# A change to a kernel

A Trainium2 kernel in raw Bass. Each change is traced through the code before it is run; then its result is given, and at the end why.

## The inputs

From the reference program:

~~~python
D_MODEL = 1024
BATCH = 1
SEQ = 256
DEPTH = 2
HEAD_DIM = 64
HEADS_PER_GROUP = 4
GROUP_WIDTH = HEADS_PER_GROUP * HEAD_DIM
N_MIXERS = 4
D_MIX = N_MIXERS * GROUP_WIDTH
MLA_Q_RANK = 192
MLA_KV_RANK = 128
MLA_NOPE_DIM = HEAD_DIM
MLA_ROPE_DIM = 32
MLA_V_DIM = HEAD_DIM
ROPE_THETA = 10000.0
Q_BLOCK = 128
MOBA_BLOCK = 256
MOBA_TOPK = 3
MOBA_Q_CHUNK = 32
CONV_WIDTH = 31
NUM_BUCKETS = 32
MAX_DISTANCE = 1024
NORM_EPS = 1e-6
COLS_MLA = MLA_Q_RANK + MLA_KV_RANK + MLA_ROPE_DIM
COLS_SB = 3 * GROUP_WIDTH
COLS_MOBA = 3 * GROUP_WIDTH
COLS_CONV = 2 * GROUP_WIDTH
COLS_GATE = D_MIX
D_IN_PROJ = COLS_MLA + COLS_SB + COLS_MOBA + COLS_CONV + COLS_GATE
SPLITS = [COLS_MLA, COLS_MLA + COLS_SB, COLS_MLA + COLS_SB + COLS_MOBA,
          COLS_MLA + COLS_SB + COLS_MOBA + COLS_CONV]
CHUNK = 64
N_MIXERS_2 = 2
GLA_HEADS = 4
GLA_DK = D_MODEL // 2
GLA_DV = D_MODEL
GLA_DK_HEAD = GLA_DK // GLA_HEADS
GLA_DV_HEAD = GLA_DV // GLA_HEADS
GLA_GATE_RANK = 16
MAX_REL = 128
def setup_inputs(seed=0):
    out = dict(first_inputs(seed))
    for name, value in second_inputs(seed + 1).items():
        if name != "x":
            out[name + "_2"] = value
    return out
def setup_inputs(seed=0):
    import zlib
    import numpy as np
    out = dict(_drawn_inputs(seed))
    spreads = {}
    factors = {'mla_q_norm_g': 5.222,
     'mla_kv_norm_g': 2.984,
     'conv_ln_b': 3.386,
     'gla_b_gk_2': 7.111,
     'gla_g_norm_2': 23.59,
     'att_b_in_2': 7.52,
     'att_rel_bias_2': 5.903}
    for name, (base, spread) in spreads.items():
        noise = np.random.default_rng([zlib.crc32(name.encode()), seed]).standard_normal(out[name].shape)
        drawn = base * np.exp(spread * noise) if base else spread * noise
        out[name] = __import__('jax').numpy.asarray(drawn.astype(out[name].dtype))
    for name, factor in factors.items():
        out[name] = (out[name] * factor).astype(out[name].dtype)
    return out
~~~

## The kernel

This version passes the check below. Parts that the changes do not touch are left out, as marked.

~~~python
from contextlib import ExitStack
import math
import concourse.bass as bass
from concourse import mybir
import numpy as np
F32 = mybir.dt.float32
U32 = mybir.dt.uint32
I32 = mybir.dt.int32
ALU = mybir.AluOpType
ACT = mybir.ActivationFunctionType
P = 128
S = 256
NT = S // P
D = 1024
KC = D // P
DEPTH = 2
# ... lines 17 to 21 left out
MLA_IN = QR + KVR + RD
# ... lines 23 to 25 left out
GW = H * HD
# ... lines 27 to 29 left out
UNIT = 2048
SLOTS = 6
# ... lines 32 to 50 left out
GLA = 512
# ... lines 52 to 60 left out
NG = 16 + AG
N_GLA = DEPTH * U1
# ... lines 63 to 65 left out
SEVEN = GROUPS - 1
GW_AT = [w + w // 2 for w in range(12)] + [NG - 4 + w for w in range(4)]
GA_AT = [3 * a + 2 for a in range(6)] + [18 + a for a in range(AG - 6)]
ADA_1 = [N_GLA + n for n in GA_AT] + [N_FF0 + 3 + 3 * g for g in range(SEVEN - 1)] + [N_FF0 + 2 + 3 * (SEVEN - 1)]
# ... lines 70 to 74 left out
        self.sem, self.per = sem, per
    def at(self, layer, k):
        return layer * self.per + k if self.per else k
class Chain:
    def __init__(self, eng, sem):
        self.eng, self.sem, self.n = eng, sem, 0
    def do(self, ins):
        ins.then_inc(self.sem, 1)
        self.n += 1
    def pass_waits(self):
        self.eng.sem_inc(self.sem, 1)
        self.n += 1
    def sync(self, back=0):
        self.eng.wait_ge(self.sem, self.n - back)
def build(nc, x, units, cols, small, post_g, consts, onehot, rel_bias, ccol, crow_in, colb_in, ada_rows,
          ln_rows, low_in, gk_in, att_line, v_row, out):
    with ExitStack() as ctx:
        def sb(name, shape, dt=F32):
            return ctx.enter_context(nc.sbuf_tensor(name, shape, dt))
        def sem(name):
            return ctx.enter_context(nc.semaphore(name))
# ... lines 96 to 99 left out
        G, A = bank[:4], bank[4:]
# ... lines 101 to 108 left out
        raw = sb("raw", [P, SLOTS, UNIT])
        xt = sb("xt", [P, NT, D])
        xs = sb("xs", [P, NT, D])
        hT = sb("hT", [P, KC, S])
        gateT = sb("gateT", [P, KC, S])
# ... lines 114 to 154 left out
        arena = sb("arena", [P, ARENA])
# ... lines 156 to 198 left out
        ytmp = view2(NT, D)
# ... lines 200 to 202 left out
        state = view3(3, H, S)
        la, las = (state[:, i].rearrange("p h s -> p (h s)").rearrange("p (t d) -> p t d", t=NT) for i in range(2))
        cum = state[:, 2]
        epos, eneg, eend = view3(H, S), view3(H, S), view3(H, S)
        qf, qb, kf, kb, ke = (view3(H, S) for _ in range(5))
        ken = view3(NT, H, P)
        vg = yT.rearrange("p k s -> p (k s)").rearrange("p (t d) -> p t d", t=NT)
# ... lines 210 to 219 left out
        tsum = view4(4, 4, P)
# ... lines 221 to 226 left out
        used = [sem(f"used{i}") for i in range(SLOTS)]
# ... lines 228 to 232 left out
        act_step, dve_step = sem("act_step"), sem("dve_step")
        ones_ready, rr_psum, rr_ready, cact_ready = sem("ones_ready"), sem("rr_psum"), sem("rr_ready"), sem("cact_ready")
        crow_landed, crow_tanh = sem("crow_landed"), sem("crow_tanh")
        x_new = event("x_new", 2)
# ... lines 237 to 280 left out
        y_part, eps_ready = sem("y_part"), sem("eps_ready")
        var_ready, root_ready = event("var_ready", NT), event("root_ready", NT)
        us_act, us_dve = event("us_act", 3 * KC // 2), event("us_dve", KC // 2)
# ... lines 284 to 290 stand in the diff
            "og_psum", "og_sq", "og_ready", "ogp_ready", "yg_ready"))
        relu_ready, hid_ready = event("relu_ready", 3), event("hid_ready", GROUPS + 1)
        hsum_ready, wsum_ready, seven_ready = event("hsum_ready", SEVEN), event("wsum_ready", SEVEN), event("seven_ready", 1)
        up_half, prod_ready = event("up_half", SEVEN - 1), event("prod_ready", 2 * (SEVEN - 1))
        tsum_ready, usum_ready = event("tsum_ready", 1), event("usum_ready", SEVEN - 1)
# ... lines 296 to 298 left out
        wsum_last = gateT[:].rearrange("p a b -> p (a b)").rearrange("p (i n) -> p i n", i=4)
        usum = [b[:].rearrange("p a b -> p (a b)").rearrange("p (i k n) -> p i k n", i=4, k=4) for b in (ytmp, gateT)]
        SB = G + A[1:4]
        OUT_PARTS = ((0, slice(0, D)), (1, slice(0, 512)), (1, slice(512, D)))
# ... lines 303 to 308 stand in the diff
            eng.wait_ge(used[n % SLOTS], turns + n // SLOTS + 1)
        def wait_output(eng, l, t):
            if t == 0:
# ... lines 312 to 317 left out
        def _(sp):
# ... lines 319 to 322 left out
            for s in range(SLOTS):
                sp.dma_start(raw[:, s, :], units[s, :, :]).then_inc(landed[s], 16)
# ... lines 325 to 328 left out
            with sp.Fori(1, N_UNITS // SLOTS) as i:
                for s in range(SLOTS):
                    sp.wait_ge(used[s], i)
                    sp.dma_start(raw[:, s, :], units[i * SLOTS + s, :, :]).then_inc(landed[s], 16)
            for i, (t, c) in enumerate(OUT_PARTS):
                sp.wait_ge(xu_ready.sem, xu_ready.at(3, i + 1))
                sp.dma_start(out[0, t * P:(t + 1) * P, c], xt[:, t, c]).then_inc(y_out, 16)
# ... lines 336 to 341 stand in the diff
            pool.memset(relb[:], 1.0).then_inc(ones_ready, 1)
            for l in range(DEPTH):
                pool.dma_start(pre[:, l, :], cols[l, :, C_PRE:C_PRE + KC]).then_inc(pre_in, 16)
            def layer_vectors(l):
                if l > 0:
                    pool.wait_ge(x_new.sem, x_new.at(l, 2))
                pool.dma_start(col[:], cols[l, :, :]).then_inc(layer_in.sem, 16)
                pool.dma_start(sm[:], small[l, :, :]).then_inc(layer_in.sem, 16)
                pool.dma_start(gb[:], post_g[l, :, :].to_broadcast([P, D])).then_inc(layer_in.sem, 16)
# ... lines 351 to 354 left out
            pool.dma_start(crow[:], crow_in.to_broadcast([P, D])).then_inc(crow_landed, 16)
# ... lines 356 to 364 left out
            for l in range(1, DEPTH):
                layer_vectors(l)
            pool.wait_ge(x_new.sem, 2 * DEPTH + 2)
            pool.dma_start(gate_row[:].rearrange("p r d -> p (r d)"), ada_rows[:, 0:3 * D].to_broadcast([P, 3 * D])).then_inc(row_in, 16)
# ... lines 369 to 374 stand in the diff
            norm_rows(1)
            pool.wait_ge(xn_ready.sem, xn_ready.at(0, 2))
            pool.dma_start(gate_row[:, 0, :], ada_rows[:, 3 * D:].to_broadcast([P, D])).then_inc(row_in, 16)
            pool.dma_start(vrow[:], v_row.to_broadcast([P, D])).then_inc(line2_in, 16)
# ... lines 379 to 401 left out
        def _(act):
# ... lines 403 to 410 left out
            def head_copy(h0, j, banks, again=False):
# ... lines 412 to 415 left out
                act.activation(probsT[:, b, :], banks[b][:, 0:384], ACT.Copy).then_inc(pt_ready.sem, 1)
            act.wait_ge(ccol_in, 16)
            act.activation(cact[:], cact[:], ACT.Silu).then_inc(cact_ready, 1)
            act.preload_act_table_set("sqrt_and_others")
            act.wait_ge(eps_ready, 2)
            def x_square(l, t):
                act.wait_ge(x_new.sem, x_new.at(l, t + 1))
# ... lines 423 to 442 left out
            act.wait_ge(pre_in, 16 * DEPTH)
            layer_input(0, 0)
            for l in range(DEPTH):
# ... lines 446 to 449 left out
                for t in range(NT):
                    act.activation(mu[:, t, :], A[t][:, 0:MLA_IN], ACT.Copy).then_inc(mu_ready.sem, 1)
# ... lines 452 to 465 left out
                act.activation(qkB[:, 0], G[2][:], ACT.Copy, scale=HD_SCALE).then_inc(qk_ready.sem, 1)
                act.wait_ge(cnp_ready.sem, cnp_ready.at(l, 1))
                act.activation(cT[:, 0, :], A[2][:, 0:S], ACT.Copy, scale=col[:, C_QG:C_QG + 1]).then_inc(ct_ready.sem, 1)
                act.activation(cT[:, 2, :], A[2][:, S:2 * S], ACT.Copy, scale=col[:, C_KVG:C_KVG + 1]).then_inc(ct_ready.sem, 1)
# ... lines 470 to 472 left out
                act.activation(qkB[:, 1], G[3][:], ACT.Copy).then_inc(qk_ready.sem, 1)
                act.wait_ge(up_ready.sem, up_ready.at(l, 1))
                for t in range(NT):
                    act.activation(qn[:, t].rearrange("p h d -> p (h d)"), A[t][:, 0:H * QD], ACT.Copy).then_inc(upc_ready.sem, 1)
                act.wait_ge(up_ready.sem, up_ready.at(l, 2))
                for t in range(NT):
                    kv = A[2 + t][:].rearrange("p (h d) -> p h d", h=H)
                    act.activation(kn[:, t, :, 0:HD], kv[:, :, 0:HD], ACT.Copy).then_inc(upc_ready.sem, 1)
                    act.activation(va[:, t], kv[:, :, HD:], ACT.Copy).then_inc(upc_ready.sem, 1)
                wait_used(act, T1 * l, U_V1)
                for t in range(NT):
                    act.activation(vBC[:, t, :], G[t][:], ACT.Copy).then_inc(v_ready.sem, 1)
# ... lines 485 to 493 left out
                act.activation(qkC[:, 0], G[0][:], ACT.Copy, scale=HD_SCALE).then_inc(qk_ready.sem, 1)
                wait_used(act, T1 * l, U_CK)
                act.activation(qkC[:, 1], G[1][:], ACT.Copy).then_inc(qk_ready.sem, 1)
                for i, (dst, h0, b) in enumerate(((qT, 0, A[2]), (qT, 2, A[3]), (kT, 0, A[1]), (kT, 2, A[2]))):
                    act.wait_ge(qkp_ready.sem, qkp_ready.at(l, i + 1))
                    act.activation(dst[0:QD, h0:h0 + 2, :], b[0:QD, :], ACT.Copy).then_inc(qkT_ready.sem, 1)
# ... lines 500 to 547 left out
            def relu_groups(n0, per):
# ... lines 549 to 551 left out
                for g in range(1, SEVEN):
# ... lines 553 to 555 left out
                    act.activation(prod[:, 0:4].rearrange("p i n -> p (i n)"), A[0][:], ACT.Copy).then_inc(prod_ready.sem, 1)
                    wait_used(act, 0, n0 + 1 + step * (g - 1))
                    act.activation(prod[:, 4:7].rearrange("p i n -> p (i n)"), A[0][:, 0:3 * P], ACT.Copy).then_inc(prod_ready.sem, 1)
# ... lines 559 to 569 left out
            act.activation(low[0:16, :], A[1][0:16, 0:S], ACT.Copy).then_inc(low_ready, 1)
# ... lines 571 to 577 left out
            act.wait_ge(cump_ready, 1)
            for g in range(2):
                act.activation(cum[:, 2 * g:2 * g + 2, :], A[g][:], ACT.Copy).then_inc(cum_ready, 1)
            act.wait_ge(cum_ready, 2)
            act.activation(epos[:], cum[:], ACT.Exp).then_inc(decay_ready, 1)
            act.activation(eneg[:], cum[:], ACT.Exp, scale=-1.0).then_inc(decay_ready, 1)
            for h in range(H):
                for c in range(S // CHUNK):
# ... lines 586 to 603 stand in the diff
            for t in range(NT):
                act.wait_ge(og_psum, t + 1)
                for h in range(H):
                    act.activation(ytmp[:, t, h * S:(h + 1) * S], A[2 * t + h // 2][:, (h % 2) * S:(h % 2 + 1) * S],
                                   ACT.Square, accum_out=ss[:, 4 * t + h:4 * t + h + 1]).then_inc(og_sq, 1)
            gates(2)
# ... lines 610 to 642 left out
        def _(dve):
# ... lines 644 to 658 left out
            def row_unit(n, before, i, dst):
                wait_landed(dve, 0, n)
                for c in range(2):
# ... lines 662 to 672 left out
                    else:
                        ins.then_inc(used[n % SLOTS], 1)
            def column_unit(n, dst):
                wait_landed(dve, 0, n)
                ch.pass_waits()
                for c in range(2):
# ... lines 679 to 683 left out
                    else:
                        ins.then_inc(used[n % SLOTS], 1)
# ... lines 686 to 741 left out
            def coefficients(lay):
                wait_used(dve, 0, (U1 + A_AT[A1 - 1], ADA_1[19])[lay])
# ... lines 744 to 761 left out
                dve.sem_inc(coef_ready.sem, 1)
# ... lines 763 to 771 left out
            def x_scale(l, t):
                dve.wait_ge(ss_ready.sem, ss_ready.at(l, t + 1))
                root_of(t, ssx)
                dve.tensor_scalar(xs[:, t, :], xt[:, t, :], rst[:, t:t + 1], None, ALU.mult).then_inc(xs_ready.sem, 1)
            def y_norm(l, t):
# ... lines 777 to 781 left out
                dve.scalar_tensor_tensor(xt[:, t, :], xs[:, t, :], rst[:, t:t + 1], xt[:, t, :], ALU.mult,
                                         ALU.add).then_inc(x_new.sem, 1)
            dve.memset(xg[:, :, 0:TAPS - 1], 0.0).then_inc(x_new.sem, 2)
# ... lines 785 to 787 left out
            dve.wait_ge(pre_in, 16 * DEPTH)
            for l in range(DEPTH):
# ... lines 790 to 812 left out
                for i, op in enumerate((ALU.subtract, ALU.add)):
                    dve.tensor_tensor(kn[:, :, :, HD + 16 * i:HD + 16 * (i + 1)],
                                      tmp[2 * i].unsqueeze(2).to_broadcast([P, NT, H, 16]),
                                      tmp[2 * i + 1].unsqueeze(2).to_broadcast([P, NT, H, 16]), op).then_inc(rope_ready.sem, 1)
# ... lines 817 to 846 left out
                for i in range(3):
# ... lines 848 to 850 left out
                    dve.tensor_tensor(v, v, keep.unsqueeze(1).to_broadcast([P, nh, P]), ALU.mult).then_inc(nl_ready.sem, 1)
# ... lines 852 to 859 left out
                def gate(g):
# ... lines 861 to 863 left out
                    if g < 3:
                        dve.scalar_tensor_tensor(gateT[:, c, :], th[:], 1.0, x, ALU.add, ALU.mult).then_inc(silu_ready.sem, 1)
                    else:
                        ch.do(dve.tensor_scalar(th[:], th[:], 0.5, 0.5, ALU.mult, ALU.add))
                        ch.sync()
                        dve.tensor_tensor(gateT[:, c, :], th[:], x, ALU.mult).then_inc(silu_ready.sem, 1)
# ... lines 870 to 881 left out
                for v in (v0, v1):
                    dve.tensor_tensor(v, v, keep.unsqueeze(1).to_broadcast([P, H, P]), ALU.mult).then_inc(at_ready.sem, 1)
                head_norm(8 * l, 1)
                for j in range(2 * H):
# ... lines 886 to 909 left out
                    if j == 3:
                        inv_root(2 * l + 2, 2)
                        for t in range(NT):
                            dve.tensor_scalar(cnat[:, t, :], G[2][:, t * GW:(t + 1) * GW], bag[:, t, 0:1],
                                              rs[:, t:t + 1], ALU.subtract, ALU.mult).then_inc(cnat_ready.sem, 1)
# ... lines 915 to 940 left out
            def ada_unit_1(n, idx):
                part, i = idx // 4, idx % 4
                if part in (2, 5):
                    row_unit(n, ADA_1[idx - 1], i, ada[:, part // 3 * D:(part // 3 + 1) * D])
                else:
                    m = (0, 1, 3, 4).index(part)
                    column_unit(n, acc[:, 1, m * KC + 2 * i:m * KC + 2 * i + 2])
# ... lines 948 to 1019 left out
            def x_piece(s, i):
# ... lines 1021 to 1024 left out
                if i < 2:
                    ch.do(dve.tensor_tensor(xt[:, t, :], xs[:, t, :], ln_row[:, 0, :], ALU.mult))
# ... lines 1027 to 1033 left out
                        ins.then_inc(xu_ready.sem, 1)
            def x_rows(s):
                for i in range(4):
                    x_piece(s, i)
# ... lines 1038 to 1044 stand in the diff
                ch.do(dve.tensor_tensor(tsum[:, 0], b[0][1], b[0][0], ALU.subtract))
                ch.do(dve.tensor_tensor(tsum[:, 2], b[1][1], b[0][1], ALU.subtract))
# ... lines 1047 to 1053 stand in the diff
                u = usum[g % 2]
                wait_landed(dve, 0, n)
                ch.do(dve.tensor_tensor(u[:, 0], a[1][0], a[1][1], ALU.add))
                ch.do(dve.tensor_tensor(u[:, 2], a[0][0], a[1][0], ALU.subtract))
                ch.sync(1)
                ch.do(dve.tensor_tensor(u[:, 1], u[:, 0], a[0][0], ALU.subtract))
                ch.sync()
                dve.tensor_tensor(u[:, 3], a[0][1], u[:, 1], ALU.subtract).then_inc(usum_ready.sem, 1)
            def up_half_sums(s, g):
                dve.wait_ge(prod_ready.sem, prod_ready.at(s // 2, 2 * g - 1))
                ch.do(dve.tensor_tensor(csum[:, 0:5:4], prod[:, 0:1].to_broadcast([P, 2, P]), prod[:, 1:3], ALU.add))
# ... lines 1065 to 1067 left out
            def up_rest_sums(s, g):
                dve.wait_ge(prod_ready.sem, prod_ready.at(s // 2, 2 * g))
                ch.do(dve.tensor_tensor(csum[:, 6], csum[:, 4], prod[:, 5], ALU.add))
                ch.do(dve.tensor_tensor(csum[:, 2:4], csum[:, 5:6].to_broadcast([P, 2, P]), prod[:, 4:6], ALU.add))
# ... lines 1072 to 1077 left out
            def hidden_sums(s, g, k):
# ... lines 1079 to 1085 left out
                dve.tensor_tensor(hsum[:, k, 3], a[0][1], hsum[:, k, 1], ALU.subtract).then_inc(hsum_ready.sem, 1)
            def weight_sums(n, w=wsum):
# ... lines 1088 to 1094 left out
                dve.tensor_tensor(w[:, 3], w[:, 1], b[1][0], ALU.subtract).then_inc(wsum_ready.sem, 1)
            def seven_sums(last):
# ... lines 1097 to 1104 left out
                dve.sem_inc(bank_free.sem, 1)
# ... lines 1106 to 1109 left out
                ch.do(dve.tensor_tensor(c[1][0], c[1][0], p[3], ALU.subtract))
                ch.sync(2)
                dve.tensor_tensor(c[0][1], c[0][1], p[2], ALU.add).then_inc(seven_ready.sem, 1)
            def half_residual(s, h):
                lay, g = s // 2, s % 2
                c = slice(h * 512, (h + 1) * 512)
                dve.wait_ge(seven_ready.sem, seven_ready.at(lay, 1))
                for t in range(NT):
                    ch.do(dve.tensor_tensor(ytmp[:, t, c], ytmp[:, t, c], gate_row[:, GATE_ROW[lay, g], c], ALU.mult))
                for t in range(NT):
                    ch.sync(1)
                    ch.do(dve.scalar_tensor_tensor(xt[:, t, c], xt[:, t, c], ALPHA, ytmp[:, t, c], ALU.mult, ALU.add))
# ... lines 1122 to 1128 stand in the diff
                    up_half_sums(s, g + 1)
                    weight_sums(n0 + 2 + step * g)
                    up_rest_sums(s, g + 1)
                    hidden_sums(s, g + 1, (g + 1) % 3)
# ... lines 1133 to 1139 left out
                    if per == 9:
                        ada_unit_1(ADA_1[AG + g], AG + g)
                if per == 9:
                    ada_unit_1(ADA_1[AG + SEVEN - 1], AG + SEVEN - 1)
                    coefficients(1)
                dve.wait_ge(gate_used.sem, gate_used.at(lay, 2))
                dve.wait_ge(xu_ready.sem, xu_ready.at(s - 1, 1))
                seven_sums(n)
                k = SEVEN % 3
                for c in range(2):
# ... lines 1150 to 1175 stand in the diff
                for i, m in enumerate((lower, upper)):
                    if i:
                        dve.wait_ge(att_ready, 2 * t + 1)
                    dve.copy_predicated(att[:, :, t, :], m.unsqueeze(1).to_broadcast([P, H, P]),
                                        A[2 * t + i][:].rearrange("p (h q) -> p h q", h=H)).then_inc(att_ready, 1)
            for c, (b0, b1) in ((1, G[2:4]), (2, G[0:2])):
# ... lines 1182 to 1186 left out
                for h in range(H):
                    e = (c + 1) * CHUNK - 1
                    dve.scalar_tensor_tensor(state[:, c, h, :], state[:, c - 1, h, :], epos[:, h, e:e + 1],
                                             (b0, b1)[h // 2][:, (h % 2) * S:(h % 2 + 1) * S], ALU.mult,
                                             ALU.add).then_inc(st_ready, 1)
            for a in (4, 5):
                ada_unit_1(ADA_1[a], a)
# ... lines 1194 to 1200 left out
            for q in range(4):
                dve.wait_ge(ogp_ready, q + 1)
                for i in range(2):
                    c = 2 * q + i
                    dve.scalar_tensor_tensor(yT[:, c, :], G[q][:, i * S:(i + 1) * S], colb[:, B_GN + c:B_GN + c + 1],
                                             gateT[:, c, :], ALU.mult, ALU.mult).then_inc(yg_ready, 1)
# ... lines 1207 to 1257 left out
        def _(pe):
            def unit_t(turns, n, act_t, b):
                s = n % SLOTS
                wait_landed(pe, turns, n)
                for c in range(2):
                    for k in range(KC):
                        mm = pe.matmul(b[:, c * S:(c + 1) * S], raw[:, s, k * 256 + c * P:k * 256 + (c + 1) * P],
                                       act_t[:, k, :], start=(k == 0), stop=(k == KC - 1))
                mm.then_inc(used[s], 1)
            def unit_n(turns, n, act_t, banks, half, width=512):
                s = n % SLOTS
                wait_landed(pe, turns, n)
                for t in range(NT):
                    for k in range(4):
                        mm = pe.matmul(banks[t][:, 0:width], act_t[:, 4 * half + k, t * P:(t + 1) * P],
                                       raw[:, s, k * 512:k * 512 + width],
                                       start=(half == 0 and k == 0), stop=(half == 1 and k == 3))
                mm.then_inc(used[s], 1)
# ... lines 1276 to 1305 left out
            def first_units(l, t):
                for half, u in enumerate((U_MLA0, U_MLA1)):
                    wait_landed(pe, T1 * l, u)
                    for k in range(4):
                        if t == 1 and half == 1:
                            pe.wait_ge(ht_dve.sem, ht_dve.at(l, k + 1))
                        else:
                            pe.wait_ge(ht_act.sem, ht_act.at(l, 8 * t + 4 * half + k + 1))
# ... lines 1314 to 1316 left out
                    if t == NT - 1:
                        mm.then_inc(used[u % SLOTS], 1)
            def last_units(l):
                for u in (U_O2, U_O3):
                    wait_landed(pe, T1 * l, u)
                for t in range(NT):
                    for i, u in enumerate((U_O2, U_O3)):
# ... lines 1324 to 1326 left out
                        if t == 1:
                            mm.then_inc(used[u % SLOTS], 1)
# ... lines 1329 to 1471 left out
            def modulation(lay):
                wait_used(pe, 0, (U1 + A_AT[3], ADA_1[23])[lay])
# ... lines 1474 to 1491 left out
            def unit_tile(s, n, b, t, after=0):
# ... lines 1493 to 1501 left out
                if t == NT - 1:
                    mm.then_inc(used[n % SLOTS], 1)
            def seven_products(s, n, g, part=None, stop=False, wsum=wsum):
# ... lines 1505 to 1507 left out
                def product(i, x, y):
                    return pe.matmul(SB[i][:], x, y, start=False, stop=stop)
# ... lines 1510 to 1514 left out
                if part != 0:
# ... lines 1516 to 1521 left out
                    product(3, a[1][1], wsum[:, 3]).then_inc(used[n % SLOTS], 1)
            def up_products(s, n, g, part):
# ... lines 1524 to 1526 left out
                def product(i, x, y):
                    for k in range(4):
                        mm = pe.matmul(A[0][:, i * P:(i + 1) * P], x(k), y(k), start=k == 0, stop=k == 3)
                    return mm
# ... lines 1531 to 1536 left out
                elif part == "half":
                    pe.wait_ge(tsum_ready.sem, tsum_ready.at(lay, 1))
                    pe.wait_ge(usum_ready.sem, usum_ready.at(lay, g))
                    product(2, lambda k: u[:, 1, k], lambda k: tsum[:, 1, k])
                    product(3, lambda k: u[:, 2, k], lambda k: tsum[:, 2, k]).then_inc(up_half.sem, 1)
                else:
# ... lines 1543 to 1545 left out
                    product(2, lambda k: u[:, 3, k], lambda k: hT[:, 4 + k, P:S]).then_inc(used[n % SLOTS], 1)
            def last_group(s, n):
# ... lines 1548 to 1550 left out
                for c in range(2):
# ... lines 1552 to 1556 left out
                    mm.then_inc((last_up.sem, used[n % SLOTS])[c], 1)
# ... lines 1558 to 1568 left out
                mm.then_inc(used[n % SLOTS], 1)
            def net(s, n0, per):
# ... lines 1571 to 1576 left out
                for b in SB:
                    if b is A[3]:
                        up_products(s, n0 + 1, 1, "half")
                        pe.wait_ge(relu_ready.sem, relu_ready.at(s // 2, 1))
                    pe.matmul(b[:], zeros[:, 0:P], zeros[:], start=True, stop=False)
                for g in range(SEVEN - 1):
                    n = n0 + 1 + step * g
                    if g > 0:
                        up_products(s, n, g + 1, "first tile")
                        up_products(s, n, g + 1, "half")
                    seven_products(s, n + 1, g, 0)
                    up_products(s, n, g + 1, "rest")
                    seven_products(s, n + 1, g, 1)
# ... lines 1590 to 1595 stand in the diff
                for w in range(2):
                    unit_tile(0, N_GLA + GW_AT[w], G[w], t, 3 + 4 * w if t == 0 else 0)
                if t == 0:
                    modulation(0)
            pe.wait_ge(gla_in, 32)
            for k in range(KC):
                wait_tile(0, 1, k)
                mm = pe.matmul(A[1][0:16, 0:S], wlow[:, k, :], hT[:, k, :], start=(k == 0), stop=(k == KC - 1))
            mm.then_inc(lowp_ready, 1)
            pe.wait_ge(low_ready, 1)
            pe.wait_ge(gate_used.sem, 2)
# ... lines 1607 to 1644 stand in the diff
                    mm = pe.matmul(b[h // 2][:, (h % 2) * S:(h % 2 + 1) * S], ken[r, c // 2, h, :],
                                   vg[r, c // 2, h * S:(h + 1) * S], start=True, stop=True)
                mm.then_inc(stp_ready, 1)
            pe.wait_ge(st0_ready, 2)
            for t in range(NT):
# ... lines 1650 to 1652 left out
                for h in range(H):
                    o = A[2 * t + h // 2][:, (h % 2) * S:(h % 2 + 1) * S]
                    if t > 0:
                        pe.matmul(o, att[:, h, t, :], vg[:, t, h * S:(h + 1) * S], start=True, stop=False)
                    for c in range(2 * t, 2 * t + 2):
                        r = slice(CHUNK * (c % 2), CHUNK * (c % 2) + CHUNK)
                        if t == 0:
                            mm = pe.matmul(o[r, :], att[:, h, t, r], vg[:, t, h * S:(h + 1) * S], start=True, stop=c == 0)
                        if c > 0:
                            mm = pe.matmul(o[r, :], qf[:, h, c * CHUNK:(c + 1) * CHUNK], state[:, c - 1, h, :],
                                           start=False, stop=True)
                mm.then_inc(og_psum, 1)
            for g in range(2, 4):
                unit_t(0, N_GLA + GW_AT[8 + g], hT, G[g])
            pe.wait_ge(og_ready, 8)
            for q in range(4):
                if q == 2:
                    pe.wait_ge(gate_ready, 4)
# ... lines 1671 to 1681 left out
            for t in range(NT):
                for h in range(2):
# ... lines 1684 to 1688 left out
                    else:
                        mm.then_inc(used[(n + h) % SLOTS], 1)
# ... lines 1691 to 1693 left out
            def value_tile(qd, t):
# ... lines 1695 to 1699 left out
                if t == NT - 1:
                    mm.then_inc(used[n % SLOTS], 1)
# ... lines 1702 to 1722 left out
            def four_heads(qd, more=True):
# ... lines 1724 to 1748 left out
                else:
# ... lines 1750 to 1758 left out
                    out_part(N_ATT + 13, G[3], 1, 0, 4, start=True).then_inc(used[(N_ATT + 13) % SLOTS], 1)
                    out_part(N_ATT + 14, G[1], 1, 6, 8, stop=True).then_inc(used[(N_ATT + 14) % SLOTS], 1)
                    out_part(N_ATT + 15, G[3], 1, 4, 8, stop=True).then_inc(used[(N_ATT + 15) % SLOTS], 1)
# ... lines 1762 to 1805 left out
def t_unit(w, c0):
    return w[:, c0:c0 + 256].reshape(KC, P, 256).transpose(1, 0, 2).reshape(P, UNIT)
def n_unit(w, c0, half, width=512):
    u = np.zeros((P, 4, 512), w.dtype)
    u[:, :, :width] = w[half * 512:(half + 1) * 512, c0:c0 + width].reshape(4, P, width).transpose(1, 0, 2)
    return u.reshape(P, UNIT)
# ... lines 1812 to 1820 left out
def lay_out(i):
# ... lines 1822 to 1825 left out
    g0 = cv0 + 2 * GW
    cols, small = [], []
    for l in range(DEPTH):
        w, wo = i["w_in"][l], i["w_out"][l]
        v = np.concatenate([w[:, sb0 + 2 * GW:mo0], w[:, mo0 + 2 * GW:cv0]], 1)
        ws = [n_unit(w, 0, 0, MLA_IN), n_unit(w, 0, 1, MLA_IN), t_unit(w, cv0), t_unit(w, cv0 + GW)]
        ws += [t_unit(w, sb0), t_unit(w, sb0 + GW), n_unit(v, 0, 0), n_unit(v, 0, 1)]
        ws += [t_unit(w, mo0), t_unit(w, mo0 + GW)]
        ws += [t_unit(w, g0 + 256 * g) for g in range(4)]
        ws += [n_unit(wo, 512 * c, half) for half in range(2) for c in range(2)]
        layer = [None] * U1
        for n, u in zip(W_AT, ws):
            layer[n] = u
        for a, n in enumerate(A_AT):
# ... lines 1840 to 1842 left out
        cols.append(np.concatenate([
# ... lines 1844 to 1849 left out
        small.append(np.concatenate([
            uq.reshape(2, P, H * QD).transpose(1, 0, 2).reshape(P, 768), i["mla_w_ukv"][l],
            i["conv_pw_w"][l].reshape(2, P, GW).transpose(1, 0, 2).reshape(P, 512)], 1))
    ada1 = [ada_unit(i["w_ada_2"][1], a) if a // 4 in (2, 5) else ada_columns(i["w_ada_2"][1], a // 4, a % 4)
# ... lines 1854 to 1861 stand in the diff
        part[n] = u
    units += part
    for l in range(DEPTH):
        w1, w2 = i["ff_w1_2"][l], i["ff_w2_2"][l]
        f1 = [t_unit(w1, 256 * g) for g in range(GROUPS)]
        f2 = [w2[256 * g:256 * (g + 1)].reshape(2, P, D).transpose(1, 0, 2).reshape(P, UNIT) for g in range(GROUPS)]
        units.append(f1[0])
        for g in range(1, SEVEN):
            units += [f1[g], f2[g - 1]]
            if l == 0:
                units.append(ada1[AG + g - 1])
        units.append(f2[SEVEN - 1])
        if l == 0:
            units.append(ada1[AG + SEVEN - 1])
        units += [f1[SEVEN], f2[SEVEN]]
        if l == 0:
            w, wo = i["att_w_in_2"][0], i["att_w_out_2"][0]
            for qd in range(H):
                units += [t_unit(w, part * D + GW * qd) for part in range(3)]
            units += [n_unit(wo, 512 * c, half) for half in range(2) for c in range(2)]
    b_ada, b_in = i["b_ada_2"].reshape(DEPTH, 6, D), i["att_b_in_2"][0].reshape(3, D)
    ln_g, ln_b = i["ln_g_2"].reshape(2 * DEPTH, D), i["ln_b_2"].reshape(2 * DEPTH, D)
# ... lines 1884 to 1899 left out
def kernel(**inputs):
# ... lines 1901 to 1904 left out
    args = [nc.dram_tensor(n, a.shape, F32, kind="ExternalInput").ap() for n, a in arrays.items()]
    args.append(nc.dram_tensor("out_dram", (1, S, D), F32, kind="ExternalOutput").ap())
    build(nc, *args)
    return run(nc, [arrays], core_ids=[0]).results[0]["out_dram"]
~~~

## The check

Each version is built for the chip and then run in the instruction-level simulator with its race detector on. The run must end, and the outputs must be finite and agree with the reference within bounds. A version can fail by a data race, a semaphore race, a deadlock, NaN or inf, wrong values, a read of memory that it has not written, or a refusal by the build. The simulator fills memory that was never written with NaN and refuses most reads of bytes that still belong to an earlier tile.

## Change 1, to the kernel above

~~~diff
--- before.py
+++ after.py
@@ -284,7 +284,7 @@
         xn_ready, xu_ready = event("xn_ready", 2), event("xu_ready", 1)
         lowp_ready, low_ready, lgp_ready, las_ready = (sem(n) for n in ("lowp_ready", "low_ready", "lgp_ready", "las_ready"))
         la_ready, cump_ready, cum_ready, decay_ready = (sem(n) for n in ("la_ready", "cump_ready", "cum_ready", "decay_ready"))
-        qkm_ready, vg_ready, gate_ready = sem("qkm_ready"), sem("vg_ready"), sem("gate_ready")
+        qkm_ready, gate_ready = sem("qkm_ready"), sem("gate_ready")
         attp_ready, att_ready, kep_ready, ken_ready = (sem(n) for n in ("attp_ready", "att_ready", "kep_ready", "ken_ready"))
         stp_ready, st0_ready, st_ready = sem("stp_ready"), sem("st0_ready"), sem("st_ready")
         og_psum, og_sq, og_ready, ogp_ready, yg_ready = (sem(n) for n in (
@@ -303,6 +303,20 @@
         bc_ready, cur_ready = event("bc_ready", 1), event("cur_ready", 2)
         qa_ready, ka_ready = event("qa_ready", 2), event("ka_ready", 2)
         v4_ready, oq_ready = event("v4_ready", 2), event("oq_ready", 1)
+        four = lambda b: b.rearrange("p (i k n) -> p i k n", i=4, k=4)
+        flat = lambda b: b[:].rearrange("p a b -> p (a b)")
+        mix_tsum = four(flat(xs))
+        MIX_SUMS = [four(flat((ytmp, gateT)[u % 2])) for u in range(7)]
+        MIX_SUMS.append(four(state[:, 0:2].rearrange("p i h s -> p (i h s)")))
+        MIX_BANKS = ((G[2], G[3]), (A[2], A[3]), (G[2], G[3]), (A[2], A[3]), (A[0], A[1]), (A[2], A[3]),
+                     (G[0], G[1]), (G[2], G[3]))
+        MIX_OUT = [[ke[:, 2 * u + c].rearrange("p (t n) -> p t n", t=NT) for c in range(2)] for u in range(2)]
+        MIX_OUT += [[vg[:, :, S * u + c * P:S * u + (c + 1) * P] for c in range(2)] for u in range(4)]
+        MIX_OUT += [[gateT[:, 2 * u + c].rearrange("p (t n) -> p t n", t=NT) for c in range(2)] for u in range(2)]
+        mix_tmp = [b[:, 0:384].rearrange("p (i n) -> p i n", i=3) for b in (
+            ken.rearrange("p t h d -> p (t h d)"), cum.rearrange("p h s -> p (h s)"))]
+        msum_ready, mtsum_ready, mix_drained, pool_step = (sem(n) for n in (
+            "msum_ready", "mtsum_ready", "mix_drained", "pool_step"))
         def wait_landed(eng, turns, n):
             eng.wait_ge(landed[n % SLOTS], 16 * (turns + n // SLOTS + 1))
         def wait_used(eng, turns, n):
@@ -336,6 +350,7 @@
             sp.wait_ge(y_out, 16 * len(OUT_PARTS))
         @block.gpsimd
         def _(pool):
+            ch = Chain(pool, pool_step)
             pool.memset(zeros[:], 0.0).then_inc(zeros_ready, 1)
             pool.memset(eps[:], LN_EPS).then_inc(eps_ready, 1)
             pool.memset(eps_x[:], EPS).then_inc(eps_ready, 1)
@@ -369,6 +384,25 @@
             pool.dma_start(ln_row[:].rearrange("p g d -> p (g d)"), ln_rows[0, :, :].to_broadcast([P, 2 * D])).then_inc(lnrow_in, 16)
             pool.memset(low[0:32, :], 1.0).then_inc(low_ones, 1)
             pool.memset(att[:], 0.0).then_inc(att_zero, 1)
+            def mixer_weights(u):
+                n = N_GLA + GW_AT[2 + u]
+                w = raw[:, n % SLOTS, :].rearrange("p (k n) -> p k n", k=KC)
+                a = [[w[:, 4 * k:4 * k + 4, c * P:(c + 1) * P] for k in range(2)] for c in range(2)]
+                d = MIX_SUMS[u]
+                wait_landed(pool, 0, n)
+                if u >= 2:
+                    wait_used(pool, 0, N_GLA + GW_AT[u])
+                ch.do(pool.tensor_tensor(d[:, 0], a[1][0], a[1][1], ALU.add))
+                ch.do(pool.tensor_tensor(d[:, 2], a[0][0], a[1][0], ALU.subtract))
+                ch.sync(1)
+                ch.do(pool.tensor_tensor(d[:, 1], d[:, 0], a[0][0], ALU.subtract))
+                ch.sync()
+                pool.tensor_tensor(d[:, 3], a[0][1], d[:, 1], ALU.subtract).then_inc(msum_ready, 1)
+            pool.wait_ge(x_new.sem, x_new.at(DEPTH, 2))
+            for u in range(8):
+                if u == 7:
+                    pool.wait_ge(cump_ready, 1)
+                mixer_weights(u)
             def norm_rows(s):
                 pool.wait_ge(xu_ready.sem, xu_ready.at(s - 1, 1))
                 pool.dma_start(ln_row[:].rearrange("p g d -> p (g d)"), ln_rows[s, :, :].to_broadcast([P, 2 * D])).then_inc(lnrow_in, 16)
@@ -586,18 +620,19 @@
                     e = (c + 1) * CHUNK
                     act.activation(eend[:, h, e - CHUNK:e], cum[:, h, e - CHUNK:e], ACT.Exp, scale=-1.0,
                                    bias=cum[:, h, e - 1:e]).then_inc(decay_ready, 1)
-            for c in range(2):
-                wait_used(act, 0, N_GLA + GW_AT[5 + 2 * c])
-                for t in range(NT):
-                    act.activation(vg[:, t, c * 512:(c + 1) * 512], A[(2 + t, t)[c]][:], ACT.Copy).then_inc(vg_ready, 1)
-            def gates(g0):
-                for g in (g0, g0 + 1):
-                    wait_used(act, 0, N_GLA + GW_AT[8 + g])
-                    act.activation(gateT[:, 2 * g:2 * g + 2, :], G[g][:], ACT.Silu).then_inc(gate_ready, 1)
-            gates(0)
             act.wait_ge(kep_ready, 1)
             for t in range(NT):
                 act.activation(ken[:, t].rearrange("p h d -> p (h d)"), G[2 + t][:], ACT.Copy).then_inc(ken_ready, 1)
+            def gates(g0):
+                for g in (g0, g0 + 1):
+                    c = slice(2 * g, 2 * g + 2)
+                    if g0 == 0:
+                        act.wait_ge(mix_drained, 7 + g)
+                        act.activation(gateT[:, c, :], gateT[:, c, :], ACT.Silu).then_inc(gate_ready, 1)
+                    else:
+                        wait_used(act, 0, N_GLA + GW_AT[8 + g])
+                        act.activation(gateT[:, c, :], G[g][:], ACT.Silu).then_inc(gate_ready, 1)
+            gates(0)
             act.wait_ge(stp_ready, 1)
             for g in range(2):
                 act.activation(state[:, 0, 2 * g:2 * g + 2, :], G[g][:], ACT.Copy).then_inc(st0_ready, 1)
@@ -1038,7 +1073,7 @@
             def square(s):
                 dve.wait_ge(relu_ready.sem, relu_ready.at(s // 2, 1))
                 dve.tensor_tensor(hid[:, 0], relu[:], relu[:], ALU.mult).then_inc(hid_ready.sem, 1)
-            def token_sums(s):
+            def token_sums(s, tsum, told):
                 dve.wait_ge(us_act.sem, us_act.at(s, 12))
                 dve.wait_ge(us_dve.sem, us_dve.at(s, 4))
                 b = [[hT[:, 4 * k:4 * k + 4, t * P:(t + 1) * P] for t in range(NT)] for k in range(2)]
@@ -1047,7 +1082,7 @@
                 ch.sync(1)
                 ch.do(dve.tensor_tensor(tsum[:, 1], b[1][1], tsum[:, 0], ALU.subtract))
                 ch.sync()
-                dve.tensor_tensor(tsum[:, 3], b[1][0], tsum[:, 1], ALU.subtract).then_inc(tsum_ready.sem, 1)
+                dve.tensor_tensor(tsum[:, 3], b[1][0], tsum[:, 1], ALU.subtract).then_inc(told, 1)
             def up_sums(n, g):
                 w = raw[:, n % SLOTS, :].rearrange("p (k n) -> p k n", k=KC)
                 a = [[w[:, 4 * k:4 * k + 4, c * P:(c + 1) * P] for k in range(2)] for c in range(2)]
@@ -1122,7 +1157,7 @@
                 ch.sync()
             def groups(s, n0, per):
                 step, lay = per // 3, s // 2
-                token_sums(s)
+                token_sums(s, tsum, tsum_ready.sem)
                 square(s)
                 hidden_sums(s, 0, 0)
                 for g in range(SEVEN - 1):
@@ -1150,26 +1185,54 @@
                     dve.wait_ge(relu_ready.sem, relu_ready.at(lay, 2 + c))
                     dve.tensor_tensor(hid[:, k, c], relu[:, c], relu[:, c], ALU.mult).then_inc(hid_ready.sem, 1)
                     half_residual(s, c)
+            def mixer_sums(u):
+                b = [x[:].rearrange("p (i n) -> p i n", i=4) for x in MIX_BANKS[u]]
+                c, o = mix_tmp[u // 6], MIX_OUT[u]
+                wait_used(dve, 0, N_GLA + GW_AT[2 + u])
+                ch.do(dve.tensor_copy(c[:, 2], b[0][:, 0]))
+                ch.sync()
+                ch.do(dve.tensor_tensor(o[0][:, 0], c[:, 2], b[0][:, 1], ALU.add))
+                ch.do(dve.tensor_tensor(c[:, 0], c[:, 2], b[0][:, 2], ALU.add))
+                ch.sync()
+                ch.do(dve.tensor_tensor(c[:, 1], c[:, 0], b[0][:, 3], ALU.add))
+                ch.do(dve.tensor_tensor(c[:, 2], c[:, 0], b[1][:, 1], ALU.add))
+                ch.sync(1)
+                ch.do(dve.tensor_tensor(o[1], c[:, 1:2].to_broadcast([P, NT, P]), b[1][:, 0:2], ALU.add))
+                ch.sync(1)
+                ch.do(dve.tensor_tensor(o[0][:, 1], c[:, 2], b[1][:, 2], ALU.add))
+                ch.sync()
+                dve.sem_inc(mix_drained, 1)
             stage_tiles(0, UB[1][1])
+            token_sums(0, mix_tsum, mtsum_ready)
             gate_rows(0)
             ada_unit_1(ADA_1[0], 0)
             dve.wait_ge(las_ready, 1)
             for t in range(NT):
                 dve.scalar_tensor_tensor(la[:, t, :], A[t][:], 0.0, las[:, t, :], ALU.min, ALU.subtract).then_inc(la_ready, 1)
             ada_unit_1(ADA_1[1], 1)
-            for i, u in enumerate((1, 3)):
-                wait_used(dve, 0, N_GLA + GW_AT[u])
+            mixer_sums(0)
+            mixer_sums(1)
+            for i in range(2):
                 dve.wait_ge(decay_ready, 18 if i else 2)
                 for g in range(2):
-                    b, c = G[2 * i + g][:].rearrange("p (h s) -> p h s", h=2), slice(2 * g, 2 * g + 2)
+                    b, c = G[g][:].rearrange("p (h s) -> p h s", h=2), slice(2 * g, 2 * g + 2)
                     if i == 0:
                         for dst, e in ((qf, epos), (qb, eneg)):
                             dve.scalar_tensor_tensor(dst[:, c, :], b, GLA_SCALE, e[:, c, :], ALU.mult, ALU.mult).then_inc(qkm_ready, 1)
                     else:
-                        for dst, e in ((kf, eneg), (kb, epos), (ke, eend)):
-                            dve.tensor_tensor(dst[:, c, :], b, e[:, c, :], ALU.mult).then_inc(qkm_ready, 1)
-            for a in (2, 3):
-                ada_unit_1(ADA_1[a], a)
+                        for dst, e in ((kf, eneg), (kb, epos)):
+                            dve.tensor_tensor(dst[:, c, :], ke[:, c, :], e[:, c, :], ALU.mult).then_inc(qkm_ready, 1)
+                        dve.wait_ge(qkm_ready, 6 + 3 * g)
+                        dve.tensor_tensor(ke[:, c, :], ke[:, c, :], eend[:, c, :], ALU.mult).then_inc(qkm_ready, 1)
+                if i == 0:
+                    mixer_sums(2)
+            mixer_sums(3)
+            ada_unit_1(ADA_1[2], 2)
+            mixer_sums(4)
+            mixer_sums(5)
+            ada_unit_1(ADA_1[3], 3)
+            mixer_sums(6)
+            mixer_sums(7)
             dve.wait_ge(att_zero, 1)
             for t in range(NT):
                 dve.wait_ge(attp_ready, t + 1)
@@ -1590,6 +1653,27 @@
                 n = n0 + 1 + step * (SEVEN - 1)
                 seven_products(s, n, SEVEN - 1, stop=True, wsum=wsum_last)
                 last_group(s, n + step - 1)
+            def mixer_unit(u, free=None):
+                n = N_GLA + GW_AT[2 + u]
+                w = raw[:, n % SLOTS, :].rearrange("p (k n) -> p k n", k=KC)
+                a, b, ts = MIX_SUMS[u], MIX_BANKS[u], mix_tsum
+                def product(i, x, y):
+                    for k in range(4):
+                        l, r = (y(k), x(k)) if 2 <= u < 6 else (x(k), y(k))
+                        mm = pe.matmul(b[i // 4][:, (i % 4) * P:(i % 4 + 1) * P], l, r, start=k == 0, stop=k == 3)
+                    return mm
+                wait_landed(pe, 0, n)
+                if free is not None:
+                    pe.wait_ge(mix_drained, free)
+                product(0, lambda k: w[:, k, 0:P], lambda k: hT[:, k, 0:P])
+                product(1, lambda k: w[:, 4 + k, 0:P], lambda k: hT[:, 4 + k, 0:P])
+                pe.wait_ge(mtsum_ready, 1)
+                pe.wait_ge(msum_ready, u + 1)
+                product(2, lambda k: a[:, 1, k], lambda k: ts[:, 1, k])
+                product(3, lambda k: a[:, 2, k], lambda k: ts[:, 2, k])
+                product(4, lambda k: w[:, 4 + k, P:S], lambda k: ts[:, 3, k])
+                product(5, lambda k: a[:, 0, k], lambda k: ts[:, 0, k])
+                product(6, lambda k: a[:, 3, k], lambda k: hT[:, 4 + k, P:S]).then_inc(used[n % SLOTS], 1)
             for t in range(NT):
                 pe.wait_ge(x_new.sem, x_new.at(DEPTH, t + 1))
                 transposes(0, t, xt, UB[t])
@@ -1607,38 +1691,39 @@
             for t in range(NT):
                 mm = pe.matmul(A[t][:], low[0:17, t * P:(t + 1) * P], wgk[0:17, :], start=True, stop=True)
             mm.then_inc(lgp_ready, 1)
-            for w in range(2, 4):
-                unit_t(0, N_GLA + GW_AT[w], hT, G[w])
+            mixer_unit(0)
+            mixer_unit(1)
             pe.wait_ge(la_ready, 2)
             for h in range(H):
                 for t in range(NT):
                     mm = pe.matmul(A[h // 2][:, (h % 2) * S + t * P:(h % 2) * S + (t + 1) * P], la[:, t, h * P:(h + 1) * P],
                                    cummat, start=True, stop=True)
             mm.then_inc(cump_ready, 1)
-            for half in range(2):
-                unit_n(0, N_GLA + GW_AT[4 + half], hT, A[2:4], half)
+            mixer_unit(2, 1)
+            mixer_unit(3, 2)
             pe.wait_ge(cum_ready, 2)
-            for half in range(2):
-                unit_n(0, N_GLA + GW_AT[6 + half], hT, A[0:2], half)
-            for g in range(2):
-                pe.wait_ge(qkm_ready, 2 * g + 2)
-                unit_t(0, N_GLA + GW_AT[8 + g], hT, G[g])
+            mixer_unit(4)
+            mixer_unit(5, 4)
+            pe.wait_ge(qkm_ready, 4)
+            mixer_unit(6)
             pe.wait_ge(qkm_ready, 10)
             for t in range(NT):
                 for h in range(H):
                     mm = pe.transpose(G[2 + t][:, h * P:(h + 1) * P], ke[:, h, t * P:(t + 1) * P], ident)
             mm.then_inc(kep_ready, 1)
-            pe.wait_ge(vg_ready, 4)
+            pe.wait_ge(ken_ready, 2)
+            mixer_unit(7)
+            pe.wait_ge(mix_drained, 6)
             for t in range(NT):
                 c = slice(t * P, (t + 1) * P)
                 for i, (k, q) in enumerate(((kf, qf), (kb, qb))):
                     for h in range(H):
                         mm = pe.matmul(A[2 * t + i][:, h * P:(h + 1) * P], k[:, h, c], q[:, h, c], start=True, stop=True)
                 mm.then_inc(attp_ready, 1)
-            pe.wait_ge(gate_ready, 2)
-            pe.wait_ge(ken_ready, 2)
             for c, b in ((0, G[0:2]), (1, G[2:4]), (2, G[0:2])):
-                if c == 2:
+                if c < 2:
+                    pe.wait_ge(mix_drained, 7 + c)
+                else:
                     pe.wait_ge(st0_ready, 2)
                 r = slice(CHUNK * (c % 2), CHUNK * (c % 2) + CHUNK)
                 for h in range(H):
@@ -1854,8 +1939,7 @@
             for a in range(6 * D // 256)]
     w, wo = i["gla_w_in_2"][0], i["gla_w_out_2"][0]
     ws = [t_unit(w, 256 * c) for c in range(4)]
-    ws += [n_unit(w, 2 * GLA + 512 * c, half) for c in range(2) for half in range(2)]
-    ws += [t_unit(w, 2 * GLA + D + 256 * c) for c in range(4)]
+    ws += [t_unit(w, 2 * GLA + 256 * c) for c in range(8)]
     ws += [n_unit(wo, 512 * c, half) for half in range(2) for c in range(2)]
     part = [None] * NG
     for n, u in zip(GW_AT + GA_AT, ws + ada1[:AG]):
~~~

### Trace

1. The hunks in order.
 - Semaphores: `vg_ready` goes.
 - New names: `mix_tsum` in `xs`; `MIX_SUMS` in `ytmp`, `gateT` and `state[:, 0:2]`; `MIX_BANKS`; `MIX_OUT` in `ke`, `vg`, `gateT`; `mix_tmp` in `ken` and `cum`; four semaphores.
 - Pool: a `Chain` and `mixer_weights(u)` for u 0..7.
 - ACT: the `vg` copies go, `ken` copies move ahead of `gates(0)`, and `gates(0)` works in place on `gateT`.
 - DVE: `token_sums` takes its target; `mixer_sums(u)` is added; q and k scaling is rewritten.
 - PE: `mixer_unit(u, free)` replaces ten unit calls, and several waits move.
 - Host: eight `t_unit` slabs replace the v and gate units.

2. Host slabs. `ws` is 4 + 8 + 4 = 16 entries, as before. `GW_AT` starts 0,1,3,4,6,7,9,10,12,13,15,16. Unit u sits at index 2+u: u 0,1 are k, u 2..5 are v, u 6,7 are the first two gates. The remaining `unit_t` calls for g 2,3 use indices 10,11, the last two gate slabs. This agrees.

3. Is the seven-product algebra right? With A the weights and B the tokens: d0=A21+A22, d1=d0−A11, d2=A11−A21, d3=A12−d1. Token sums are T1=B12−B11, T2=B22−T1, T3=B22−B12, T4=B21−T2. The first bank holds A11B11, A12B21, d1T2, d2T3; the second holds A22T4, d0T1, d3B22. `mixer_sums` forms U2=P1+d1T2, U3=U2+d2T3, U4=U2+d0T1, then C11, C21=U3+A22T4, C22=U3+d0T1, C12=U4+d3B22. All four are right. For v the operands swap, so the result is tokens by columns, which fits `vg[:, :, S*u + c*P...]`.

4. Written bits. Each product is four matmuls, `start=k == 0`, into 128 columns. A later start in the bank clears bits but not data, and by then the earlier group is complete. The Trainium skill's PSUM page says only bits are cleared, so this holds.

5. Legality. Pool reads `raw` and writes SBUF only. DVE's `tensor_copy` first moves P1 to SBUF, so each later add has only one PSUM operand. That respects the limit of one PSUM tensor input.

6. Pool's reuse of sum buffers. For u=2, `wait_used(pool, 0, N_GLA + GW_AT[u])` is index 2, the unit of u=0, which last read that buffer. For u=6 it is the unit of u=4. u=7 writes `state[:, 0:2]` after `cump_ready`, when PE has finished reading `la`. Raw slabs are released by product 6, after `msum_ready` at u+1, so Pool has read them.

7. Banks, one by one.
 - Unit 2 (G2,G3) waits drained 1; unit 3 (A2,A3) waits drained 2.
 - Unit 4 (A0,A1) follows `cum_ready` 2; unit 5 (A2,A3) waits drained 4.
 - Unit 6 (G0,G1) follows `qkm_ready` 4, raised when q has left G0 and G1.
 - Transposes into G2,G3 follow `qkm_ready` 10, which DVE raises after `mixer_sums(2)`.
 - Unit 7 (G2,G3) follows `ken_ready` 2; the attention products wait drained 6; state c=0 and c=1 wait 7 and 8.
 Unit 1 now enters A2,A3 earlier than before; the earlier users' lines are left out, so no finding rests there.

8. k scaling counts. i=0 gives 4 increments. At i=1, g=0 gives kf, kb: 6, the wait is 6, then ke: 7. For g=1: 9, the wait is 9, then 10. PE's wait for 10 is met, and the in-place `ke` product follows both reads.

9. The removed waits. `pe.wait_ge(vg_ready, 4)` is covered by drained 6. `gate_ready` 2 protected G0,G1, now covered by drained 7. The later `gateT` reads for q=0 follow `st0_ready`, raised by ACT behind `gates(0)` on its strict FIFO queue. The `ken_ready` wait only moved earlier.

10. The scratch `mix_tmp`. `c = mix_tmp[u // 6]` picks `ken` flattened, floats 0..383 per partition, for u 0..5, and `cum` for 6,7. The `cum` half is safe: DVE has waited `decay_ready` 18, so ACT has finished reading it. Who else writes `ken`? ACT: `act.wait_ge(kep_ready, 1)`, then `act.activation(ken[:, t]...)`. `ken[:, 0]` is floats 0..511, so the scratch lies wholly inside ACT's first copy. Must all of sums 0..5 be finished when `kep_ready` rises?

11. Follow PE back from `kep_ready`. The transposes need `qkm_ready` 10, which DVE raises before `mixer_sums(3)`. Before them stand `mixer_unit(6)` with no `free`, and `mixer_unit(5, 4)`, which needs drained 4. So sums 0..3 are done. Sums 4 and 5 come on DVE after `ada_unit_1(ADA_1[2], 2)`. `mixer_sums(4)` waits only for unit 4's `used`; nothing between it and the transposes feeds back to PE. `mix_drained` 5 or 6 is first demanded at `pe.wait_ge(mix_drained, 6)`, after `kep_ready` and after `ken_ready`.

12. Can another path order them? Pool's u=6 needs its slab N_GLA+12 landed and `used` of unit 4, raised by PE. `mixer_unit(6)` needs slab N_GLA+12, whose load reuses the slot of N_GLA+6, v's first unit; loads up to it release slots through +6. ADA slabs +8 and +11, which DVE consumes around sums 4 and 5, are not among them. ACT's own waits before `ken` are `cum_ready` 2 and `kep_ready` 1. No chain remains.

13. The consequence. ACT may write `ken[:, 0]` while DVE writes and reads `c[:, 0]`, `c[:, 1]`, `c[:, 2]` there for v units 4 and 5. Either `vg` gets wrong sums, or DVE leaves scratch in `ken`, which PE then uses for the state update. On the usual timing DVE may finish first, but no semaphore says so.

14. Deadlock. ACT waits `kep_ready`, PE reaches it with drained 4; PE waits `ken_ready`, ACT supplies it; ACT then waits drained 7 and 8, which DVE raises after units 6 and 7. The chain moves on. Gate sums land in `gateT` after unit 5 has read its weight sums there, as `wait_used` of unit 6 shows.

15. Weighing: the arithmetic, banks and counts hold. The unordered pair is DVE's scratch in `ken` for `mixer_sums(4)` and `(5)` against ACT's `ken` copies. It is missing order on every schedule, and a race detector is likely to report it before values are compared. The forecast is a data race.

Verdict before the run: it fails with a data race (chance of passing: 8 in 100).

### Result

The version failed with a data race.

~~~text
RaceCondition: Single-core race (core 0)
WRITE(arena) without proper synchronization with prior op READ(arena) which is DVE instruction #622, but this WRITE is only synchronized with DVE instructions through #604.
Prior Instruction I-2035 : DVE TensorTensor wait:S[dve_step]>=426 out=[dt.float32@yT_set+1792:[[2048, 128], [1, 128]]] in=[dt.float32@arena_set+19040:[[21104, 128], [1, 128]], dt.float32@bank_set+3840:[[4096, 128], [1, 128]]] op=AluOpType.add  update:S[dve_step]++1
Current Instruction I-626 : ACT Activation wait:S[kep_ready]>=1 out=[dt.float32@arena_set+18784:[[21104, 128], [1, 512]]] in=[dt.float32@bank_set+1024:[[4096, 128], [1, 512]], 0, 1, 0] func=ActivationFunctionType.Copy  update:S[ken_ready]++1
~~~

## Trying a fix

Steps 10 to 13 found this. I-2035 (DVE #622) is the last add of `mixer_sums(5)`: arena 19040 is `c[:, 2]`, 256 floats past `ken` at 18784. I-626 is ACT's `ken[:, 0]` copy, holding only `kep_ready`. It needs `mix_drained` 6 as well.

~~~diff
--- before.py
+++ after.py
@@ -622,4 +622,5 @@
                                    bias=cum[:, h, e - 1:e]).then_inc(decay_ready, 1)
             act.wait_ge(kep_ready, 1)
+            act.wait_ge(mix_drained, 6)
             for t in range(NT):
                 act.activation(ken[:, t].rearrange("p h d -> p (h d)"), G[2 + t][:], ACT.Copy).then_inc(ken_ready, 1)
~~~

Increment 6 follows the closing `ch.sync()` of `mixer_sums(5)`, so every scratch access in `ken` precedes ACT's copies. No cycle appears: sums 4 and 5 need PE units 4 and 5, which stand before `kep_ready`, and `ADA_1[2]`, none of which needs these copies. Sums 6 and 7 use `cum`. The remaining risk is a later race or a value error that the first report hid, perhaps in left-out lines. Chance of passing: 85 in 100.

The patched version passed the check.

The run confirms that ACT's copies behind `mix_drained` 6 bring back no report and no deadlock in the simulator; the patched version was not run on a chip. The patch cures the fault, and 6 is the smallest count that covers both late sums. It gives up the overlap of the `ken` copies with sums 4 and 5.

## Why change 1 failed

The rule that decides the case is the one in the Trainium skill's overview, "Trainium Architecture — The Big Picture": the engines run independently, and unsynchronised access to the same memory is a hazard. A wait orders only the work that its signal proves finished.

Before the change, the printed code gave DVE no scratch in `ken`: ACT copied v and DVE scaled k straight from PSUM, so `kep_ready` was enough. A chip could get wrong v values or a wrong `ken` (not run).

The trace in hindsight. The forecast was right, by the real cause. Steps 10 to 12 decided it: scratch inside the first `ken` copy, and no chain from sums 4 and 5 to `kep_ready`. The message confirms the pair for sum 5. For sum 4 the same absence of order follows from the code, but the message does not name it.

One false step and one incomplete list. Step 1: "replaces ten unit calls"; the removed PE loops make 2 + 2 + 2 + 2 = 8 calls. Step 12: its list of ACT's waits before `ken` omits the printed `act.wait_ge(cump_ready, 1)`; PE raises that before `mixer_unit(2, 1)`, so it cannot order sums 4 and 5 and the finding stands.

Step 7 left the earlier users of `A[2]` and `A[3]` before unit 1 open, since those lines are left out. The patched version keeps that order, so its clean run settles the doubt for the simulator only. Step 9's claim about later `gateT` reads also leans partly on unprinted lines.

To carry over. When a new helper borrows a dead buffer as scratch, find the buffer's next writer and check that its wait proves the last call of the helper, not just the earlier ones.
